# Reordered start-up pipeline of the first RMSNorm: interleaving of squares, roots, scaling, transposes and hi/lo splits across ScalarE, VectorE and TensorE

A Trainium2 kernel in raw Bass, reviewed for correctness before it was run.

## The reference

~~~python
import jax
import jax.numpy as jnp
from jax import lax
import numpy as np
D_MODEL = 1024
BATCH = 1
SEQ = 256
DEPTH = 1
DEC_BATCH = 1
DEC_SEQ = 512
PAST_LEN = 128
RET_HEADS = 8
RET_DK = 64
RET_DV = 64
RET_WIDTH = RET_HEADS * RET_DV
RET_CHUNK = 128
ROPE_BASE = 10000.0
HG_HEADS = 4
HG_DK = 128
HG_DV = 128
HG_KDIM = HG_HEADS * HG_DK
HG_WIDTH = HG_HEADS * HG_DV
HG_CHUNK = 64
HG_SUB = 8
D_FF = 2816
CONV_W = 3
EPS = 1e-6
IN_SPLITS = (RET_HEADS * RET_DK, RET_HEADS * RET_DK, RET_WIDTH, RET_WIDTH,
             HG_KDIM, HG_KDIM, HG_KDIM, HG_WIDTH, HG_WIDTH, D_MODEL, D_MODEL)
D_IN = 2 * RET_HEADS * RET_DK + 2 * RET_WIDTH + 3 * HG_KDIM + 2 * HG_WIDTH + 2 * D_MODEL
F32 = jnp.float32
kernel_name = "hybrid_retention_hgrn2_convffn_encoder"
def rmsnorm(x, w):
    xf = x.astype(F32)
    y = xf * lax.rsqrt(jnp.mean(xf * xf, axis=-1, keepdims=True) + EPS)
    return (y * w.astype(F32)).astype(x.dtype)
def head_rms(o):
    return o * lax.rsqrt(jnp.mean(o * o, axis=-1, keepdims=True) + EPS)
def split_heads(t, n_heads):
    b, l, _ = t.shape
    return t.reshape(b, l, n_heads, -1).transpose(0, 2, 1, 3).astype(F32)
def merge_heads(t):
    b, h, l, d = t.shape
    return t.transpose(0, 2, 1, 3).reshape(b, l, h * d)
def to_chunks(t, c):
    b, h, l, d = t.shape
    return t.reshape(b, h, l // c, c, d)
def flip_seq(t):
    return jnp.flip(t, axis=2)
def rotary(x):
    l, d = x.shape[-2], x.shape[-1]
    half = d // 2
    inv_freq = ROPE_BASE ** (-jnp.arange(half, dtype=F32) / half)
    ang = jnp.arange(l, dtype=F32)[:, None] * inv_freq[None, :]
    cos, sin = jnp.cos(ang), jnp.sin(ang)
    x1, x2 = x[..., :half], x[..., half:]
    return jnp.concatenate([x1 * cos - x2 * sin, x1 * sin + x2 * cos], axis=-1)
def chunk_state_scan(decay, ds):
    def step(s, inp):
        a, d = inp
        return a * s + d, s
    _, prev = lax.scan(step, jnp.zeros(ds.shape[1:], ds.dtype), (decay, ds))
    return prev
def retention_dir(q, k, v, log_gamma, inclusive):
    C = RET_CHUNK
    qc, kc, vc = to_chunks(q, C), to_chunks(k, C), to_chunks(v, C)
    idx = jnp.arange(C, dtype=F32)
    lg = log_gamma[:, None, None]
    diff = idx[:, None] - idx[None, :]
    mask = (diff >= 0) if inclusive else (diff > 0)
    dmat = jnp.where(mask, jnp.exp(jnp.where(mask, diff, 0.0) * lg), 0.0)
    scores = jnp.einsum('bhnid,bhnjd->bhnij', qc, kc) * dmat[None, :, None]
    o_intra = jnp.einsum('bhnij,bhnje->bhnie', scores, vc)
    k_w = kc * jnp.exp((C - 1.0 - idx)[:, None] * lg)[None, :, None]
    ds = jnp.einsum('bhncd,bhnce->bhnde', k_w, vc)
    ds_n = jnp.moveaxis(ds, 2, 0)
    decay = jnp.broadcast_to(jnp.exp(C * log_gamma)[None, None, :, None, None],
                             (ds_n.shape[0], 1, ds_n.shape[2], 1, 1))
    prev = jnp.moveaxis(chunk_state_scan(decay, ds_n), 0, 2)
    q_w = qc * jnp.exp((idx + 1.0)[:, None] * lg)[None, :, None]
    o_cross = jnp.einsum('bhncd,bhnde->bhnce', q_w, prev)
    return (o_intra + o_cross).reshape(v.shape)
def hgrn2_dir(q, k, v, g):
    C, c = HG_CHUNK, HG_SUB
    ns = C // c
    qc, kc, vc, gc = [to_chunks(t, C) for t in (q, k, v, g)]
    b = jnp.cumsum(gc, axis=-2)
    b_last = b[..., -1:, :]
    ds = jnp.einsum('bhncd,bhnce->bhnde', kc * jnp.exp(b_last - b), vc)
    decay = jnp.swapaxes(jnp.moveaxis(jnp.exp(b_last), 2, 0), -1, -2)
    prev = jnp.moveaxis(chunk_state_scan(decay, jnp.moveaxis(ds, 2, 0)), 0, 2)
    o_cross = jnp.einsum('bhncd,bhnde->bhnce', qc * jnp.exp(b), prev)
    sh = qc.shape[:3] + (ns, c, qc.shape[-1])
    qs, ks, bs = qc.reshape(sh), kc.reshape(sh), b.reshape(sh)
    vs = vc.reshape(qc.shape[:3] + (ns, c, vc.shape[-1]))
    b_start = jnp.concatenate([jnp.zeros_like(bs[..., :1, -1:, :]), bs[..., :-1, -1:, :]],
                              axis=-3)
    q_t = qs * jnp.exp(bs - b_start)
    before = jnp.arange(C)[None, :] < (jnp.arange(ns) * c)[:, None]
    rel = b_start - b[..., None, :, :]
    k_t = kc[..., None, :, :] * jnp.where(before[:, :, None], jnp.exp(jnp.minimum(rel, 0.0)), 0.0)
    a_inter = jnp.einsum('bhnaid,bhnajd->bhnaij', q_t, k_t)
    o_inter = jnp.einsum('bhnaij,bhnje->bhnaie', a_inter, vc)
    tri = jnp.arange(c)[:, None] >= jnp.arange(c)[None, :]
    rel_d = bs[..., :, None, :] - bs[..., None, :, :]
    dec = jnp.where(tri[..., None], jnp.exp(jnp.minimum(rel_d, 0.0)), 0.0)
    a_diag = jnp.einsum('bhnaid,bhnajd,bhnaijd->bhnaij', qs, ks, dec)
    o_diag = jnp.einsum('bhnaij,bhnaje->bhnaie', a_diag, vs)
    o_sub = (o_inter + o_diag).reshape(vc.shape)
    return (o_cross + o_sub).reshape(v.shape)
def token_mixer(hn, w_in, lb, w_ret_norm, w_hg_norm, w_ret_up, w_hg_up, w_out):
    dt = hn.dtype
    proj = hn @ w_in
    offsets = np.cumsum(IN_SPLITS)[:-1].tolist()
    rq, rk, rv, rg, hq, hf_fwd, hf_bwd, hi, hg, ga, gb = jnp.split(proj, offsets, axis=-1)
    q = rotary(split_heads(rq, RET_HEADS))
    k = rotary(split_heads(rk, RET_HEADS)) * RET_DK ** -0.5
    v = split_heads(rv, RET_HEADS)
    log_gamma = jnp.log(1.0 - 2.0 ** (-5.0 - jnp.arange(RET_HEADS, dtype=F32)))
    o_ret = (retention_dir(q, k, v, log_gamma, True)
             + flip_seq(retention_dir(flip_seq(q), flip_seq(k), flip_seq(v), log_gamma, False)))
    ret = merge_heads(head_rms(o_ret)) * w_ret_norm.astype(F32) * jax.nn.silu(rg.astype(F32))
    q2 = jax.nn.silu(split_heads(hq, HG_HEADS))
    i2 = split_heads(hi, HG_HEADS)
    def forget(pre, lower):
        f = lower + (1.0 - lower) * jax.nn.sigmoid(pre.astype(F32))
        return split_heads(1.0 - f, HG_HEADS), split_heads(jnp.log(f), HG_HEADS)
    k_f, g_f = forget(hf_fwd, lb[0])
    k_b, g_b = forget(hf_bwd, lb[1])
    o_hg = (hgrn2_dir(q2, k_f, i2, g_f)
            + flip_seq(hgrn2_dir(flip_seq(q2), flip_seq(k_b), flip_seq(i2), flip_seq(g_b))))
    hgo = merge_heads(head_rms(o_hg)) * w_hg_norm.astype(F32) * jax.nn.silu(hg.astype(F32))
    merged = (jax.nn.sigmoid(ga.astype(F32)) * (ret.astype(dt) @ w_ret_up).astype(F32)
              + jax.nn.sigmoid(gb.astype(F32)) * (hgo.astype(dt) @ w_hg_up).astype(F32))
    return merged.astype(dt) @ w_out
def conv_ffn(hn, w_ffn_in, conv_w, conv_b, w_ffn_down):
    dt = hn.dtype
    u, v = jnp.split(hn @ w_ffn_in, 2, axis=-1)
    pad = CONV_W // 2
    up = jnp.pad(u, ((0, 0), (pad, pad), (0, 0)))
    L = u.shape[1]
    uc = conv_b
    for t in range(CONV_W):
        uc = uc + up[:, t:t + L] * conv_w[t]
    return (jax.nn.gelu(uc) * v).astype(dt) @ w_ffn_down
def encode(x, w_in, lower_bounds, w_ret_norm, w_hg_norm, w_ret_up, w_hg_up, w_out,
           norm_mix, norm_ffn, w_ffn_in, conv_w, conv_b, w_ffn_down, norm_final):
    lbs = jnp.cumsum(jax.nn.softmax(lower_bounds.astype(F32), axis=0), axis=0)
    h = x
    for l in range(DEPTH):
        h = h + token_mixer(rmsnorm(h, norm_mix[l]), w_in[l], lbs[l], w_ret_norm[l],
                            w_hg_norm[l], w_ret_up[l], w_hg_up[l], w_out[l])
        h = h + conv_ffn(rmsnorm(h, norm_ffn[l]), w_ffn_in[l], conv_w[l], conv_b[l],
                         w_ffn_down[l])
    return rmsnorm(h, norm_final)
def setup_inputs(seed: int = 0) -> dict:
    key = jax.random.key(seed)
    ks = jax.random.split(key, 16)
    def dense(k, shape, fan_in):
        return jax.random.normal(k, shape, F32) * fan_in ** -0.5
    def gain(k, shape):
        return 1.0 + 0.02 * jax.random.normal(k, shape, F32)
    return {
        "x_prompt": jax.random.normal(ks[0], (BATCH, SEQ, D_MODEL), F32),
        "x_sample": jax.random.normal(ks[1], (DEC_BATCH, DEC_SEQ, D_MODEL), F32),
        "w_in": dense(ks[2], (DEPTH, D_MODEL, D_IN), D_MODEL),
        "lower_bounds": 0.1 * jax.random.normal(ks[3], (DEPTH + 1, 2, HG_KDIM), F32),
        "w_ret_norm": gain(ks[4], (DEPTH, RET_WIDTH)),
        "w_hg_norm": gain(ks[5], (DEPTH, HG_WIDTH)),
        "w_ret_up": dense(ks[6], (DEPTH, RET_WIDTH, D_MODEL), RET_WIDTH),
        "w_hg_up": dense(ks[7], (DEPTH, HG_WIDTH, D_MODEL), HG_WIDTH),
        "w_out": dense(ks[8], (DEPTH, D_MODEL, D_MODEL), D_MODEL),
        "norm_mix": gain(ks[9], (DEPTH, D_MODEL)),
        "norm_ffn": gain(ks[10], (DEPTH, D_MODEL)),
        "w_ffn_in": dense(ks[11], (DEPTH, D_MODEL, 2 * D_FF), D_MODEL),
        "conv_w": dense(ks[12], (DEPTH, CONV_W, D_FF), CONV_W),
        "conv_b": 0.01 * jax.random.normal(ks[13], (DEPTH, D_FF), F32),
        "w_ffn_down": dense(ks[14], (DEPTH, D_FF, D_MODEL), D_FF),
        "norm_final": gain(ks[15], (D_MODEL,)),
    }
def reference(x_prompt, x_sample, w_in, lower_bounds, w_ret_norm, w_hg_norm, w_ret_up,
              w_hg_up, w_out, norm_mix, norm_ffn, w_ffn_in, conv_w, conv_b, w_ffn_down,
              norm_final):
    y_prompt = encode(x_prompt, w_in, lower_bounds, w_ret_norm, w_hg_norm, w_ret_up, w_hg_up,
                      w_out, norm_mix, norm_ffn, w_ffn_in, conv_w, conv_b, w_ffn_down,
                      norm_final)
    y_sample = encode(x_sample, w_in, lower_bounds, w_ret_norm, w_hg_norm, w_ret_up, w_hg_up,
                      w_out, norm_mix, norm_ffn, w_ffn_in, conv_w, conv_b, w_ffn_down,
                      norm_final)
    return (y_prompt, y_sample)
_drawn_inputs = setup_inputs
def setup_inputs(seed=0):
    import zlib
    import numpy as np
    out = dict(_drawn_inputs(seed))
    spreads = {}
    factors = {'lower_bounds': 8.0,
     'w_ret_norm': 28.754,
     'w_hg_norm': 27.09,
     'norm_mix': 3.305,
     'norm_ffn': 14.338,
     'conv_b': 39.736,
     'norm_final': 8.191}
    for name, (base, spread) in spreads.items():
        noise = np.random.default_rng([zlib.crc32(name.encode()), seed]).standard_normal(out[name].shape)
        drawn = base * np.exp(spread * noise) if base else spread * noise
        out[name] = jnp.asarray(drawn.astype(out[name].dtype))
    for name, factor in factors.items():
        out[name] = (out[name] * factor).astype(out[name].dtype)
    return out
~~~

## The kernel before

This version passed the check below.

Parts that the change does not touch are left out, as marked.

~~~python
from contextlib import ExitStack
import numpy as np
import concourse.bass as bass
from concourse import mybir
ALU = mybir.AluOpType
ACT = mybir.ActivationFunctionType
F32 = mybir.dt.float32
F32R = mybir.dt.float32r
U32 = mybir.dt.uint32
P = 128
D = 1024
KD = D // P
NS, NP = 512, 256
T = NS + NP
NT = T // P
GROUPS = ((0, NS), (NS, NP))
HEADS_R, DK_R = 8, 64
PAIRS = HEADS_R // 2
HEADS_H = 4
FF = 2816
NF = FF // P
EPS = 1e-6
STRIP = NS + 3 * P
UNIT = 1024
HALF = T // 2
HK = KD // 2
PIECE = UNIT // 2
U_MIX = 8
U_HG = U_MIX * HEADS_H
U_UP = U_HG + HEADS_H
U_O0 = U_UP + 3 * KD
U_O1 = U_O0 + 4
U_D = U_O1 + 4
UNITS = U_D
NQ = NF // 2
STAGES = ((0, 5, (0, 1)), (5, 9, (2, 3)), (9, 13, (4, 5)), (13, 17, (6, 7)), (17, 22, (8, 9, 10)))
# ... lines 37 to 49 left out
DOWN = [(A11, A12, S2, S1, S3, S4, A22)] * 4 + [(A11, A12, S2, S1, S4, S3, A22)]
DEST = {A11: (0, 0), A12: (0, 0), S2: (0, 1), S1: (1, 1), S3: (1, 1), S4: (0, 1), A22: (1, 0)}
ON_A = (A11, S2, S3, A22)
def down_pair(q):
    return NF + q
ORD, PLACE, FREED, PIECES, SEQ = {}, {}, {}, {}, []
# ... lines 56 to 63 left out
PLACES = _p
BASE = 2 * U_D
for _lo, _hi, _qs in STAGES:
    SEQ += list(range(_lo, _hi)) + [down_pair(_q) for _q in _qs]
LAST_Q = NQ - 1
# ... lines 69 to 77 left out
GATES = (A11, A12, A22, S3, S2, S1, S4)
# ... lines 79 to 88 left out
SUMMED = sorted(((_j, _x) for _j in SEQ[1:] for _x in (S3, S1, A22)), key=lambda f: ready(*f))
THREE_AT = {PLACE[_j, S2] - 2 if _j >= NF else PLACE[_j, A11]: _j for _j in SEQ[2:]}
def gate_form(q, x):
    return 7 * q + GATES.index(x) + 1
AF = NT * D + 7 * 2 * 2 * HALF + 2 * UNIT + 2 * PIECE + 2 * T + T + T + HALF + T + T
REGION = 4 * (AF + 14 * HK * HALF)
TILES2 = (0, 3, 1, 2, 4, 5)
HY = {0: 0, 3: 1, 1: 2, 2: 3, 4: 0, 5: 4}
PLAIN = -1
FORMS = [(0, PLAIN), (1, A22), (1, S1), (1, S2), (1, S3), (1, S4), (2, PLAIN), (3, PLAIN),
         (4, S1), (5, S1), (4, S2), (5, S2), (4, S3), (5, S3), (4, A22), (5, A22), (4, S4), (5, S4)]
FORMS_AT = {1: FORMS[0:1], 2: FORMS[1:4], 3: FORMS[4:7], 4: FORMS[7:8]}
SUMS = (S1, S2, S3, S4)
GATE_SUMS = (S3, S1, S2, S4)
FIRST_SUMS = (S1, S2, S3, A22)
V_MIX, V_FFN, V_GATE, V_CONV, V_LB = 0, 8, 16, 24, 24 + 4 * NF
V_N = V_LB + 16
LEVELS = [1 << i for i in range(9)]
JOBS = ["hoT", "roT", "diag", 1, 2, 4, "hgT", 8, 16, 32, 64, 128, 256, "hgPV", "rvT"]
MERGED = ["roT", "diag", 1, 2, 4, 8, 16, 32, 64]
MOVED = ["hoT", "hgT", 128, 256, "hgPV", "rvT"]
GATED = [0, 1, 2, 4, 5, 6, 3, 7]
# ... lines 111 to 120 left out
def after(eng, sem, value):
    if not isinstance(value, int) or value > 0:
        eng.wait_ge(sem, value)
def at(i):
    return bass.ds(i, 1)
def build(nc, x_s, x_p, units, pairs, vec, w_final, ident_d, masks_d, rot_d, strips_d, y_s, y_p):
    with ExitStack() as ctx:
        def sem(name):
            return ctx.enter_context(nc.semaphore(name))
        def persistent(name, shape, dtype=F32):
            return ctx.enter_context(nc.sbuf_tensor(name, shape, dtype))
        def region(*tensors):
            with ExitStack() as phase:
                return [phase.enter_context(nc.sbuf_tensor(n, s, d)) for n, s, d in tensors]
# ... lines 135 to 137 left out
        vecs = persistent("vecs", [P, V_N])
        hn, x_in, xn, y32, junk = region(
            ("hn", [P, 2, KD, T], F32R),
            ("x_in", [P, NT, D], F32), ("xn0", [P, 2, D], F32), ("y32_0", [P, 2, D], F32), ("junk0", [P, D], F32))
        (_, oT, kdup, _, rot, masks, rgate, qsplit, otok, tree_t, tree_q, tree_k, qh, yc, pt, vT, hv, swp,
         sig, qT, klow, rv, strips, lb, lbt, hstat) = region(
# ... lines 144 to 172 left out
        ps = ctx.enter_context(nc.psum_tensor("ps", [P, 8, 512], F32))
        psf = ps[:].rearrange("p b n -> p (b n)")
        x_ld = [sem(f"x_loaded{t}") for t in range(NT)]
        raw_ld = [sem("raw0_loaded"), sem("raw1_loaded")]
        vec_ld, mix_ld, strip_ld, fin_ld, out_st = sem("vec_loaded"), sem("mix_loaded"), sem("strip_loaded"), sem("fin_loaded"), sem("out_stored")
# ... lines 178 to 219 left out
        FIRST = {S1: sums0[:, A22, 0, :, 2 * P:3 * P], S2: sums0[:, S4, 1, :, 2 * P:3 * P], A22: sums0[:, S4, 0, :, 2 * P:3 * P]}
# ... lines 221 to 228 left out
        BANK_A, BANK_C = (0, 6), 7
# ... lines 230 to 248 left out
        GATE = {A11: ge[:, 0:HALF], A12: cb[:, 0:HALF], A22: cb[:, HALF:T], S3: gs[:, 0, :], S2: gs[:, 1, :],
# ... lines 250 to 291 left out
        def _(sp):
# ... lines 293 to 298 left out
            for t in range(NT):
                sp.dma_start(x_in[:, t, :], xs[t] if t < 4 else xp[t - 4]).then_inc(x_ld[t], 16)
            def mixer_loads(hd):
                for u in range(U_MIX):
# ... lines 303 to 328 left out
                    sp.wait_ge(flo, max(ORD[prior, A12], ORD[prior, S1]) + 1)
                sp.dma_start(raws[b][:, 0, :], pairs[j, 0]).then_inc(pu_ld[b], 16)
                if prior is not None:
                    sp.wait_ge(flo, ORD[prior, S3] + 1)
                sp.dma_start(raws[b][:, 1, 0:PIECE], pairs[j, 1][:, 0:PIECE]).then_inc(pw_ld[b], 16)
                if j == 1:
                    sp.dma_start(seconds[b], pairs[j, 0][:, 0:PIECE]).then_inc(b11_ld, 16)
                    sp.dma_start(fourth, pairs[j, 0][:, PIECE:UNIT]).then_inc(b21_ld, 16)
                if prior is not None:
                    sp.wait_ge(flo, ORD[prior, S4] + 1)
                sp.dma_start(raws[b][:, 1, PIECE:UNIT], pairs[j, 1][:, PIECE:UNIT]).then_inc(pv_ld[b], 16)
            sp.wait_ge(fdone, ORD[NF - 1, S4] + 1)
            sp.dma_start(wfin[:], w_final).then_inc(fin_ld, 16)
            ys = y_s.rearrange("(t p) d -> t p d", p=P)
            yp = y_p.rearrange("(t p) d -> t p d", p=P)
            for t in range(NT):
                sp.wait_ge(out_rdy0, t + 1)
                sp.wait_ge(out_rdy, t + 1)
                sp.dma_start(ys[t] if t < 4 else yp[t - 4], hw[:, t, :]).then_inc(out_st, 16)
            sp.wait_ge(out_st, 16 * NT)
        @blk.scalar
        def _(act):
            act.dma_start(vecs[:], vec).then_inc(vec_ld, 16)
            act.dma_start(ident[:], ident_d).then_inc(vec_ld, 16)
            def split_hi(n, slot):
                after(act, raw_ld[slot % 2], 8 * (n - slot % 2) + 16)
                after(act, unit_done, n - 3)
                act.activation(ring[:, 2 * slot:2 * slot + 2, 0, :], pieces(raw[:, slot % 2, :]), ACT.Copy).then_inc(hi_split, 1)
            def square(src, t, base, out):
                act.drain()
                act.activation(out, src, ACT.Square, accum_out=stat[:, 0, t:t + 1]).then_inc(sq_done, 1)
            def sqrt(t, base):
                act.wait_ge(var_done, base + t + 1)
                act.activation(stat[:, 2, t:t + 1], stat[:, 1, t:t + 1], ACT.Sqrt).then_inc(sd_done, 1)
            def norm_hi(t, base, y):
                act.wait_ge(y_done, base + t + 1)
                act.activation(hn[:, 0, :, t * P:(t + 1) * P], y[:, t % 2, :].rearrange("p (k n) -> p k n", k=KD),
                               ACT.Copy).then_inc(yhi_done, 1)
            act.wait_ge(seeded, 1)
            act.activation(hstat[:, 1, 0:1], hstat[:, 0, 0:1], ACT.Sqrt)
            for t in range(-3, NT):
                if t + 3 < NT:
                    act.wait_ge(x_ld[t + 3], 16)
                    square(x_in[:, t + 3, :], t + 3, 0, junk[:])
                if 0 <= t + 2 < NT:
                    sqrt(t + 2, 0)
                if t >= 0:
                    norm_hi(t, 0, y32)
                if t in (0, 1):
                    split_hi(t, t)
            act.wait_ge(yhi_done, NT)
            act.wait_ge(ylo_done, NT)
            act.dma_start(rot[:], rot_d).then_inc(mix_ld, 16)
            act.dma_start(masks[:], masks_d).then_inc(mix_ld, 16)
            act.wait_ge(lb_max, 1)
            act.activation(lbt[:, 0:2, :], lb[:], ACT.Exp).then_inc(lb_exp, 1)
            def dense(u):
                return ps[:, 2 * (u % 2):2 * (u % 2) + 2, :].rearrange("p b n -> p (b n)")[:, 0:T]
            def pair(j):
                return ps[:, 4 + 2 * (j % 2):6 + 2 * (j % 2), :].rearrange("p b n -> p (b n)")
            def sigmoid(n, i, u):
                act.wait_ge(unit_done, n + 1)
                after(act, sc, i - 2)
                ins = act.activation(sig[:, u % 2, :], dense(u), ACT.Sigmoid)
                ins.then_inc(sg, 1)
                return ins
            def free_dense(u):
                act.drain().then_inc(dfree[u % 2], 1)
            def copy_y(hd, level):
                i = level.bit_length() - 1
                act.wait_ge(k_up, 9 * hd + 1 + i)
                act.wait_ge(mj, jobs_done(hd, "diag" if i == 0 else LEVELS[i - 1]))
                act.activation(strided(yc[:], 0, [[2 * level, T // (2 * level)], [level, 2], [1, level]]),
                               facing(tree_k[:], level, 0, T), ACT.Copy).then_inc(yc_done, 1)
            def swap(hd, u, i):
                act.wait_ge(unit_done, U_MIX * hd + u + 1)
                after(act, rot_done, 2 * hd + i)
                for q in range(4):
                    to = (q ^ 1) * 32
                    ins = act.activation(swp[to:to + 32, :], dense(u)[q * 32:q * 32 + 32, :], ACT.Copy)
                ins.then_inc(swap_done, 1)
            def turn_v(hd, u, job_before):
                act.wait_ge(unit_done, U_MIX * hd + u + 1)
                after(act, mj, job_before)
                act.activation(vT[:], dense(u), ACT.Copy).then_inc(vt_done, 1)
                free_dense(u)
            def move(hd, job):
                act.wait_ge(mj, jobs_done(hd, job))
                src = pair(JOBS.index(job))
                if job == "hgT":
# ... lines 419 to 423 left out
                elif job == "hoT":
                    tile = hd + HEADS_H - 1
                    dst, src, w = (oT[:, tile, :], src[:, 0:T], vecs[:, V_GATE + tile:V_GATE + tile + 1]) if isinstance(hd, int) else (
                        oT[:, at(tile), :], src[:, None, 0:T], vecs[:, bass.ds(V_GATE + tile, 1)])
                    act.activation(dst, src, ACT.Copy, scale=w).then_inc(mv, 1)
                elif job == 128:
                    for off, m in ((P, 0), (NS, 1)):
# ... lines 431 to 455 left out
            def mixer(hd, first):
                n = U_MIX * hd
                if not first:
                    sigmoid(n - 1, 4 * hd, 7)
                split_hi(n + 2, 2)
                sigmoid(n, 4 * hd + 1, 0)
                free_dense(0)
                split_hi(n + 3, 3)
                sigmoid(n + 1, 4 * hd + 2, 1)
                free_dense(1)
                split_hi(n + 4, 0)
                if not first:
                    ret_out(hd - 1)
                    head_sqrt(hd - 1)
                sigmoid(n + 2, 4 * hd + 3, 2)
                split_hi(n + 5, 1)
                if not first:
                    move(hd, "hoT")
                copy_y(hd, 1)
                turn_v(hd, 3, 0 if first else jobs_done(hd - 1, "rvT"))
                copy_y(hd, 2)
                split_hi(n + 6, 2)
                copy_y(hd, 4)
                swap(hd, 4, 0)
                copy_y(hd, 8)
                move(hd, "hgT")
                split_hi(n + 7, 3)
                copy_y(hd, 16)
                copy_y(hd, 32)
                swap(hd, 5, 1)
                copy_y(hd, 64)
                split_hi(n + 8, 0)
                ret_hi(hd)
                turn_v(hd, 6, jobs_done(hd, "hgT"))
                after(act, rpv, 12 * hd)
                move(hd, 128)
                split_hi(n + 9, 1)
                for job in (256, "hgPV", "rvT"):
                    move(hd, job)
# ... lines 495 to 497 left out
            sigmoid(U_HG - 1, 16, 7)
            split_hi(U_HG + 2, 2)
            sigmoid(U_HG, 17, 0)
            split_hi(U_HG + 3, 3)
            sigmoid(U_HG + 1, 18, 1)
            split_hi(U_HG + 4, 0)
            ret_out(PAIRS - 1)
            head_sqrt(PAIRS - 1)
            sigmoid(U_HG + 2, 19, 0)
            split_hi(U_HG + 5, 1)
            move(HEADS_H, "hoT")
            for i, tile in enumerate(GATED):
# ... lines 510 to 516 left out
            with act.Fori(0, 2) as i2:
                for jj in range(4):
                    n = U_UP + 12 * i2 + 3 * jj
                    j = 4 * i2 + jj
                    split_hi(n + 2, (3 * jj + 2) % 4)
                    sigmoid(n, 20 + 2 * j + 1, 0)
                    free_dense(0)
                    split_hi(n + 3, (3 * jj + 3) % 4)
                    sigmoid(n + 1, 20 + 2 * j + 2, 1)
                    free_dense(1)
                    split_hi(n + 4, (3 * jj + 4) % 4)
                    act.wait_ge(m32, j + 1)
                    act.activation(merged[:, 0, at(j), :], tg[:, None, 0, :], ACT.Copy).then_inc(mhi, 1)
            for n in range(U_O0, U_O1):
                split_hi(n + 2, (n + 2) % 4)
            split_hi(U_O1 + 2, 2)
            split_hi(U_O1 + 3, 3)
            def hi_piece(i, x):
                if x in (A11, A12):
# ... lines 536 to 589 left out
            def centre(i):
# ... lines 591 to 598 left out
                act.activation(u2[:, i % 2, HALF:T], bank, ACT.Copy)
                act.activation(cb[:, HALF:T], bank, ACT.Identity, bias=b, scale=w)
                act.activation(cb[:, 0:HALF], u2[:, i % 2, 0:HALF], ACT.Identity, bias=b, scale=w).then_inc(c_done, 1)
            def gelu(i):
                act.wait_ge(conv_done, i + 1)
# ... lines 604 to 691 left out
            for t in range(3):
                act.activation(hw[:, t, early(t)], hw[:, t, early(t)], ACT.Copy, scale=stat[:, 3, t:t + 1]).then_inc(out_rdy0, 1)
            for t in range(3, NT):
                act.wait_ge(h_up, base + 3 * order.index(S3) + t - 3 + 1)
                squares(t, early(t), stat[:, 4, t:t + 1]).then_inc(half_sq, 1)
            for t in range(3, NT):
                act.wait_ge(h_up, base + 18 + t - 3 + 1)
                squares(t, late(t), stat[:, 0, t:t + 1]).then_inc(sq_done, 1)
                act.wait_ge(var_done, 2 * NT + 1 + t - 3 + 1)
                act.activation(stat[:, 2, t:t + 1], stat[:, 1, t:t + 1], ACT.Sqrt).then_inc(sd_done, 1)
                act.wait_ge(root_done, 1 + t - 3 + 1)
                act.wait_ge(weighed, 6 + t - 3 + 1)
                act.activation(hw[:, t, early(t)], hw[:, t, early(t)], ACT.Copy, scale=stat[:, 3, t:t + 1]).then_inc(out_rdy0, 1)
        @blk.vector
        def _(dve):
            def split_lo(n, slot):
                after(dve, hi_split, n + 1)
                dve.tensor_tensor(ring[:, 2 * slot:2 * slot + 2, 1, :], pieces(raw[:, slot % 2, :]),
                                  ring[:, 2 * slot:2 * slot + 2, 0, :].bitcast(F32), ALU.subtract).then_inc(lo_split, 1)
            def variance(t, base):
                dve.wait_ge(sq_done, base + t + 1)
                dve.tensor_scalar(stat[:, 1, t:t + 1], stat[:, 0, t:t + 1], 1.0 / D, EPS, ALU.mult,
                                  ALU.add).then_inc(var_done, 1)
            def scale(src, t, base, out):
                dve.wait_ge(sd_done, base + t + 1)
                dve.reciprocal(stat[:, 3, t:t + 1], stat[:, 2, t:t + 1])
                dve.drain()
                if t >= 2:
                    dve.wait_ge(tr_done, base + t - 1)
                dve.tensor_scalar(out[:, t % 2, :], src, stat[:, 3, t:t + 1], None, ALU.mult).then_inc(xn_done, 1)
            def weigh(t, base, col, bank, y):
                dve.wait_ge(tr_done, base + t + 1)
                y = y[:, t % 2, :].rearrange("p (k n) -> p k n", k=KD)
                dve.tensor_tensor(y,
                                  ps[:, bank:bank + 2, :].rearrange("p b (k n) -> p (b k) n", n=P),
                                  vecs[:, col:col + KD, None].broadcast_to([P, KD, P]), ALU.mult).then_inc(y_done, 1)
            def norm_low(t, base, y):
                dve.wait_ge(yhi_done, base + t + 1)
                y = y[:, t % 2, :].rearrange("p (k n) -> p k n", k=KD)
                dve.tensor_tensor(hn[:, 1, :, t * P:(t + 1) * P], y,
                                  hn[:, 0, :, t * P:(t + 1) * P].bitcast(F32), ALU.subtract).then_inc(ylo_done, 1)
                dve.drain()
            dve.memset(hstat[:, 0, 0:1], 1.0).then_inc(seeded, 1)
            for a in range(2):
                dve.memset(klow[64 - 64 * a:128 - 64 * a, a, :].bitcast(F32), 0.0)
            dve.wait_ge(vec_ld, 32)
            for t in range(-2, NT + 1):
                if t + 2 < NT:
                    variance(t + 2, 0)
                if 0 <= t + 1 < NT:
                    scale(x_in[:, t + 1, :], t + 1, 0, xn)
                if 0 <= t < NT:
                    weigh(t, 0, V_MIX, 4 + 2 * (t % 2), y32)
                if t > 0:
                    norm_low(t - 1, 0, y32)
                if t in (1, 2):
                    split_lo(t - 1, t - 1)
            lrow = vecs[:, V_LB:V_LB + 16].rearrange("p (r c) -> p r c", r=2)
            dve.tensor_tensor(lbt[:, 2, :], lrow[:, 0, :], lrow[:, 1, :], ALU.max)
            dve.drain()
            dve.tensor_tensor(lb[:], lrow, lbt[:, 2:3, :].broadcast_to([P, 2, 8]), ALU.subtract).then_inc(lb_max, 1)
            dve.wait_ge(lb_exp, 1)
            dve.tensor_tensor(lbt[:, 2, :], lbt[:, 0, :], lbt[:, 1, :], ALU.add)
            dve.drain()
            dve.reciprocal(lbt[:, 1, :], lbt[:, 2, :])
            dve.drain()
            dve.tensor_tensor(lb[:, 0, :], lbt[:, 0, :], lbt[:, 1, :], ALU.mult)
            dve.drain()
            dve.tensor_scalar(lb[:, 1, :], lb[:, 0, :], -1.0, 1.0, ALU.mult, ALU.add)
            dve.drain()
            def dense(u):
                return ps[:, 2 * (u % 2):2 * (u % 2) + 2, :].rearrange("p b n -> p (b n)")[:, 0:T]
            def pair(j):
                return ps[:, 4 + 2 * (j % 2):6 + 2 * (j % 2), :].rearrange("p b n -> p (b n)")
            def decay(pr, i):
                a, m = divmod(i, 6)
                dve.wait_ge(rs, 12 * pr + i + 1)
                if i >= 4:
                    dve.wait_ge(rpv, 12 * pr + i - 3)
                width = NS if m < 4 else NP
                c0 = STRIP - NS - P * (m % 4)
                dve.tensor_tensor(pt[:, (i % 4) * NS:(i % 4) * NS + width], ps[:, 4 + i % 2, 0:width],
                                  strips[:, a, c0:c0 + width], ALU.mult).then_inc(rp, 1)
            def ret_gate(i, u):
                dve.wait_ge(sg, i)
                dve.tensor_tensor(rgate[:], dense(u), sig[:, u % 2, :], ALU.mult).then_inc(sc, 1)
                dve.drain().then_inc(dfree[u % 2], 1)
            def hg_gate(hd, u):
                dve.wait_ge(sg, 17 + hd)
                dve.tensor_tensor(sig[:, u % 2, :], dense(u), sig[:, u % 2, :], ALU.mult)
                dve.drain().then_inc(dfree[u % 2], 1)
                dve.wait_ge(mv, moved_to(hd + 1, "hoT"))
                dve.tensor_tensor(oT[:, HEADS_H + hd, :], oT[:, HEADS_H + hd, :], sig[:, u % 2, :], ALU.mult).then_inc(sc, 1)
            groups = ((otok[:, 0, :].rearrange("p (c e) -> p c e", e=P), osq[:, 0, :].rearrange("p (c e) -> p c e", e=P), 0, NT, P),
                      (otok[:, 1, :].rearrange("p (c e) -> p c e", e=DK_R), osq[:, 1, :].rearrange("p (c e) -> p c e", e=DK_R), NT, 3 * NT, DK_R))
            def head_squares(pr):
                dve.wait_ge(sqh, pr + 1)
                for _, square, c0, c1, _ in groups:
                    dve.tensor_reduce(hstat[:, 2, c0:c1], square, mybir.AxisListType.X, ALU.add)
                dve.drain()
                for _, _, c0, c1, width in groups:
# ... lines 793 to 878 left out
            def mixer(hd, first):
                n = U_MIX * hd
                if not first:
                    ret_gate(4 * hd, 7)
                split_lo(n + 2, 2)
                if not first:
                    dve.wait_ge(strip_ld, 16 * hd)
# ... lines 886 to 889 left out
                if not first:
                    for i in range(6, 8):
                        decay(hd - 1, i)
                split_lo(n + 3, 3)
                if not first:
                    for i in range(8, 12):
                        decay(hd - 1, i)
                forget(hd, 1)
                split_lo(n + 4, 0)
                if not first:
                    head_squares(hd - 1)
                    head_norm(hd - 1)
                queries(hd)
                if not first:
                    ret_finish(hd)
                split_lo(n + 5, 1)
                if first:
                    dve.wait_ge(mix_ld, 32)
# ... lines 908 to 910 left out
                merge(hd, 1)
                split_lo(n + 6, 2)
                update(hd, 2)
                merge(hd, 2)
# ... lines 915 to 919 left out
                merge(hd, 8)
                split_lo(n + 7, 3)
                update(hd, 16)
                merge(hd, 16)
# ... lines 924 to 926 left out
                update(hd, 64)
                split_lo(n + 8, 0)
                merge(hd, 64)
                update(hd, 128)
                split_lo(n + 9, 1)
                ret_lo(hd)
            mixer(0, True)
            with dve.Fori(1, HEADS_H) as hd:
                mixer(hd, False)
            ret_gate(16, 7)
            split_lo(U_HG + 2, 2)
            dve.wait_ge(strip_ld, 16 * PAIRS)
            dve.wait_ge(mj, jobs_done(HEADS_H - 1, "rvT"))
# ... lines 940 to 942 left out
            for i in range(6, 8):
                decay(PAIRS - 1, i)
            split_lo(U_HG + 3, 3)
            for i in range(8, 12):
                decay(PAIRS - 1, i)
            hg_gate(1, 1)
            split_lo(U_HG + 4, 0)
            head_squares(PAIRS - 1)
            head_norm(PAIRS - 1)
            hg_gate(2, 2)
            split_lo(U_HG + 5, 1)
            ret_finish(HEADS_H)
            for i, tile in enumerate(GATED):
# ... lines 956 to 961 left out
            with dve.Fori(0, 2) as i2:
                for jj in range(4):
                    n = U_UP + 12 * i2 + 3 * jj
                    j = 4 * i2 + jj
                    split_lo(n + 2, (3 * jj + 2) % 4)
                    split_lo(n + 3, (3 * jj + 3) % 4)
                    split_lo(n + 4, (3 * jj + 4) % 4)
                    dve.wait_ge(sg, 20 + 2 * j + 2)
                    dve.wait_ge(unit_done, n + 3)
# ... lines 971 to 983 left out
            for n in range(U_O0, U_O1):
                split_lo(n + 2, (n + 2) % 4)
            split_lo(U_O1 + 2, 2)
            dve.wait_ge(h_ld, 32)
            for t in range(NT):
                dve.wait_ge(w_done, t + 1)
                residual(t, 0, t)
            split_lo(U_O1 + 3, 3)
            def sum_three(j):
                b = raw_of(j)
# ... lines 994 to 1082 left out
            def gate_lo(i, forms=None):
                q = i // 2
                for x in forms or (GATES[:1] if i % 2 == 0 else GATES[1:]):
                    dve.wait_ge(g_hi, gate_form(q, x))
                    dve.tensor_tensor(gate_place(q, x, 1), GATE[x], gate_place(q, x, 0).bitcast(F32), ALU.subtract).then_inc(g_lo, 1)
# ... lines 1088 to 1125 left out
            for d, (lo, hi, qs) in enumerate(STAGES):
# ... lines 1127 to 1160 left out
                for n, x in enumerate(DOWN[d]):
                    if hi < NF or n < 6:
                        lo_upto(PLACE[down_pair(qs[-1]), x] + 5)
                    if hi < NF:
# ... lines 1165 to 1216 left out
            r = raws[raw_of(0)]
            b11, b21, b12, b22 = (blocks(r[:, a, b * PIECE:b * PIECE + PIECE]) for a in range(2) for b in range(2))
            pool.wait_ge(mlo, KD)
            pool.wait_ge(pu_ld[raw_of(0)], 16)
            pool.wait_ge(pw_ld[raw_of(0)], 16)
            pool.wait_ge(pv_ld[raw_of(0)], 16)
            pool.tensor_tensor(FIRST[S1], b12, b11, ALU.add).then_inc(first_sum, 1)
            pool.wait_ge(first_sum, 1)
            pool.tensor_tensor(FIRST[S2], b22, FIRST[S1], ALU.add).then_inc(first_sum, 1)
            pool.tensor_tensor(b12, b22, b12, ALU.add).then_inc(first_sum, 1)
            pool.wait_ge(first_sum, 2)
            pool.tensor_tensor(FIRST[A22], b21, FIRST[S2], ALU.add).then_inc(first_sum, 1)
            pool.wait_ge(y_done, NT + 2)
            for x in SUMS:
                combine_tokens(pool, 0, x, s_done, 0)
            sum_weights(pool, 1, S3)
            sum_weights(pool, 1, S1)
            b = raw_of(1)
            pool.wait_ge(b11_ld, 16)
            pool.wait_ge(t_sum[S3][b], 16)
            pool.dma_start(seconds[b], raws[b][:, 1, 0:PIECE], accum_op=ALU.add).then_inc(second_sum, 16)
            pool.wait_ge(b21_ld, 16)
            pool.wait_ge(second_sum, 16)
            pool.dma_start(fourth, seconds[b], accum_op=ALU.add).then_inc(t_sum[A22][b], 16)
            for j, x in SUMMED:
                if j > 1:
                    sum_weights(pool, j, x)
        @blk.tensor
        def _(pe):
            def transposes(src, bank, t, base):
                pe.wait_ge(xn_done, base + t + 1)
                for k in range(KD):
                    ins = pe.transpose(ps[:, bank + k // 4, (k % 4) * P:(k % 4 + 1) * P],
                                       src[:, t % 2, k * P:(k + 1) * P], ident[:])
                ins.then_inc(tr_done, 1)
            pe.wait_ge(vec_ld, 32)
            def first_transposes(t):
                if t >= 2:
                    pe.wait_ge(y_done, t - 1)
                transposes(xn, 4 + 2 * (t % 2), t, 0)
            for t in range(4):
                first_transposes(t)
            def passes(out, piece, w0, w1, m, mt, cols, start, stop, stationary_w=True):
                for i, (a, b) in enumerate(((0, 0), (0, 1), (1, 0))):
                    w = ring[:, piece, a, w0:w1]
                    x = m[:, b, mt, cols[0]:cols[1]]
                    ins = pe.matmul(out, w if stationary_w else x, x if stationary_w else w,
                                    start=start and i == 0, stop=stop and i == 2)
                return ins
            def part(n, slot, bank, i):
                if i == 0:
                    pe.wait_ge(lo_split, n + 1)
                (c0, w), ks = (GROUPS[0], range(2 * i, 2 * i + 2)) if i < 4 else (GROUPS[1], range(4 * (i - 4), 4 * (i - 4) + 4))
                for k in ks:
                    ins = passes(ps[:, bank + (i >= 4), 0:w], 2 * slot + k // HK, k % HK * P, k % HK * P + P, hn, k, (c0, c0 + w),
                                 k == 0, k == KD - 1)
                if i == 5:
                    ins.then_inc(unit_done, 1)
            def banks(j):
                return 4 + 2 * (j % 2)
            def score(pr, i):
                a, m = divmod(i, 6)
                c0, w = GROUPS[m // 4]
                if i >= 2:
                    pe.wait_ge(rp, 12 * pr + i - 1)
                pe.matmul(ps[:, 4 + i % 2, 0:w], kdup[:, a, m * P:(m + 1) * P], qsplit[:, a, c0:c0 + w],
                          start=True, stop=False)
                pe.matmul(ps[:, 4 + i % 2, 0:w], klow[:, a, m * P:(m + 1) * P], qsplit[:, a, c0:c0 + w],
                          start=False, stop=True).then_inc(rs, 1)
            def values(pr, i):
                a, m = divmod(i, 6)
                c0, w = GROUPS[m // 4]
                pe.wait_ge(rp, 12 * pr + i + 1)
                for c in range(w // P):
                    col = c * P + 64 * a
                    ins = pe.matmul(ps[:, 6 + m // 4, col:col + 64], pt[:, (i % 4) * NS + c * P:(i % 4) * NS + (c + 1) * P],
                                    rv[:, m * P + 64 * a:m * P + 64 * a + 64], start=a == 0 and m in (0, 4) and c == 0,
                                    stop=m in (3, 5), skip_group_check=True)
                ins.then_inc(rpv, 1)
            def retention_start(pr):
                pe.wait_ge(kq_lo, pr + 1)
# ... lines 1298 to 1347 left out
                                        start=True, stop=True)
                else:
                    i = what.bit_length() - 1
                    pe.wait_ge(q_up, 9 * hd + 1 + i)
                    pe.wait_ge(k_up, 9 * hd + 1 + i)
                    cb_ = what // P
                    for m in range(NT if what == 128 else 4):
                        right = (m // cb_) % 2
                        q0 = (m // (2 * cb_)) * 2 * what + (0 if right else what)
                        ins = pe.matmul(out(m * what, what), tree_k[:, right, m * P:(m + 1) * P],
                                        tree_q[:, 1 - right, q0:q0 + what], start=True, stop=True)
                ins.then_inc(mj, 1)
            WHEN = {(3, 5): "diag", (4, 1): 1, (4, 3): 2, (4, 5): 4, (5, 0): "hgT", (5, 2): 8,
                    (5, 4): 16, (6, 0): 32, (6, 2): 64, (6, 5): 128, (7, 1): 256, (7, 3): "hgPV", (7, 5): "rvT"}
            def mixer_part(hd, first, u, i):
                k = 6 * u + i
                if not first and k == 1:
                    retention_start(hd - 1)
                if not first and 2 <= k < 14:
                    retention_part(hd - 1, k - 2)
                if not first and (u, i) == (3, 2):
                    job(hd, "hoT")
                    job(hd, "roT")
                if u > 3 or (u, i) == (3, 5):
                    if (u, i) in WHEN:
                        job(hd, WHEN[u, i], first)
            def first_units():
                for c in range(NT // 2):
                    for u in range(2):
                        if c == 0:
                            pe.wait_ge(lo_split, u + 1)
                        if u == 0:
                            pe.wait_ge(ylo_done, 2 * c + 2)
                        c0 = 2 * c * P
                        bank = 2 * u + c // 2
                        for k in range(KD):
                            ins = passes(ps[:, bank, c0 % NS:c0 % NS + 2 * P], 2 * u + k // HK, k % HK * P, k % HK * P + P, hn, k,
                                         (c0, c0 + 2 * P), k == 0, k == KD - 1)
                        if c == NT // 2 - 1:
                            ins.then_inc(unit_done, 1)
                        if c == 0:
                            first_transposes(4 + u)
            def mixer(hd, first):
                if first:
                    first_units()
                for u in range(2 if first else 0, U_MIX):
                    after(pe, dfree[u % 2], 4 * hd + u // 2)
                    for i in range(6):
                        part(U_MIX * hd + u, u % 4, 2 * (u % 2), i)
                        mixer_part(hd, first, u, i)
            mixer(0, True)
            with pe.Fori(1, HEADS_H) as hd:
                mixer(hd, False)
            for u in range(HEADS_H):
                pe.wait_ge(dfree[u % 2], 16 + u // 2)
                for i in range(6):
                    part(U_HG + u, u, 2 * (u % 2), i)
                    if (u, i) != (3, 5):
                        mixer_part(HEADS_H, False, u, i)
            with pe.Fori(0, 2) as i2:
                for jj in range(4):
                    n = U_UP + 12 * i2 + 3 * jj
                    j = 4 * i2 + jj
                    for u in range(2):
                        pe.wait_ge(dfree[u], 18 + j)
                        for i in range(6):
                            part(n + u, (3 * jj + u) % 4, 2 * u, i)
                    pe.wait_ge(lo_split, n + 3)
                    pe.wait_ge(glo, KD)
                    pe.wait_ge(upf, j + 1)
                    for kind in range(2):
                        for b, (c0, w) in enumerate(GROUPS):
                            for k in range(4 * kind, 4 * kind + 4):
                                ins = passes(ps[:, 4 + 2 * kind + b, 0:w], 2 * ((3 * jj + 2) % 4) + k // HK, k % HK * P,
                                             k % HK * P + P, gated, k, (c0, c0 + w), k % 4 == 0, k % 4 == 3)
                    ins.then_inc(unit_done, 1)
            def rows(n, k2, m, mt, t, bank, start, stop):
                return passes(ps[:, bank, :], 2 * n % 8 + k2, 0, PIECE, m, mt, (t * P, (t + 1) * P), start, stop, stationary_w=False)
            pe.wait_ge(dfree[0], 26)
            pe.wait_ge(dfree[1], 26)
            for k in range(KD):
                n = U_O0 + k // 2
# ... lines 1430 to 1522 left out
            def down(hi, qs, d, products):
                order, base, q0, q1 = DOWN[d], down_base(d), qs[0], qs[-1]
                for n, x in enumerate(order):
                    last = d == len(STAGES) - 1 and n == 6
                    steps = [(q, t) for t in range(3) for q in qs] if last else [(q, t) for q in qs for t in range(3)]
                    for q, t in steps:
                        if (n > 0 or q > q0) == (products == "first"):
                            continue
                        if t == 0:
# ... lines 1532 to 1544 left out
                        for j, (a, b) in enumerate(((0, 0), (0, 1), (1, 0))):
                            ins = pe.matmul(ps[:, down_bank(hi, x, t), :], gate_place(q, x, b)[:, t * P:(t + 1) * P],
                                            ring[:, p, a, :], start=q == q0 and j == 0 and x in (A11, A12, S1),
                                            stop=q == q1 and j == 2, skip_group_check=True)
                        if q == q1 and (last or t < 2):
                            ins.then_inc(dn, 1)
                        elif t == 2 and not last:
# ... lines 1552 to 1594 left out
def kernel(**inputs):
# ... lines 1596 to 1612 left out
    args = [nc.dram_tensor(k, v.shape, mybir.dt.from_np(v.dtype), kind="ExternalInput").ap() for k, v in arrays.items()]
    outs = [nc.dram_tensor(k, [n, D], F32, kind="ExternalOutput").ap() for k, n in (("y_s", NS), ("y_p", NP))]
# ... lines 1615 to 1618 left out
~~~

## The change

The opening RMSNorm over six token tiles is taken out of its uniform skewed loops and written as explicit per-engine schedules. ScalarE runs its squares further ahead, and VectorE starts on variances and scales before the constant vectors have landed. The hi/lo splits of the first two tiles and weight units come early, so that TensorE can start the first dense units sooner. TensorE issues only three transposes up front and spreads the other three between the first matmul groups.

~~~diff
--- before.py
+++ after.py
@@ -365,18 +365,27 @@
                 act.activation(hn[:, 0, :, t * P:(t + 1) * P], y[:, t % 2, :].rearrange("p (k n) -> p k n", k=KD),
                                ACT.Copy).then_inc(yhi_done, 1)
             act.wait_ge(seeded, 1)
             act.activation(hstat[:, 1, 0:1], hstat[:, 0, 0:1], ACT.Sqrt)
-            for t in range(-3, NT):
-                if t + 3 < NT:
-                    act.wait_ge(x_ld[t + 3], 16)
-                    square(x_in[:, t + 3, :], t + 3, 0, junk[:])
-                if 0 <= t + 2 < NT:
-                    sqrt(t + 2, 0)
-                if t >= 0:
-                    norm_hi(t, 0, y32)
-                if t in (0, 1):
-                    split_hi(t, t)
+            def first_square(t):
+                act.wait_ge(x_ld[t], 16)
+                square(x_in[:, t, :], t, 0, junk[:])
+            first_square(0)
+            for t in range(3):
+                first_square(t + 1)
+                sqrt(t, 0)
+            first_square(4)
+            norm_hi(0, 0, y32)
+            sqrt(3, 0)
+            split_hi(0, 0)
+            norm_hi(1, 0, y32)
+            split_hi(1, 1)
+            first_square(5)
+            sqrt(4, 0)
+            norm_hi(2, 0, y32)
+            sqrt(5, 0)
+            for t in range(3, NT):
+                norm_hi(t, 0, y32)
             act.wait_ge(yhi_done, NT)
             act.wait_ge(ylo_done, NT)
             act.dma_start(rot[:], rot_d).then_inc(mix_ld, 16)
             act.dma_start(masks[:], masks_d).then_inc(mix_ld, 16)
@@ -733,20 +742,35 @@
                 dve.drain()
             dve.memset(hstat[:, 0, 0:1], 1.0).then_inc(seeded, 1)
             for a in range(2):
                 dve.memset(klow[64 - 64 * a:128 - 64 * a, a, :].bitcast(F32), 0.0)
+            def first_scale(t):
+                scale(x_in[:, t, :], t, 0, xn)
+            def first_weigh(t):
+                weigh(t, 0, V_MIX, 4 + 2 * (t % 2), y32)
+            variance(0, 0)
+            for t in range(2):
+                variance(t + 1, 0)
+                first_scale(t)
             dve.wait_ge(vec_ld, 32)
-            for t in range(-2, NT + 1):
-                if t + 2 < NT:
-                    variance(t + 2, 0)
-                if 0 <= t + 1 < NT:
-                    scale(x_in[:, t + 1, :], t + 1, 0, xn)
-                if 0 <= t < NT:
-                    weigh(t, 0, V_MIX, 4 + 2 * (t % 2), y32)
-                if t > 0:
-                    norm_low(t - 1, 0, y32)
-                if t in (1, 2):
-                    split_lo(t - 1, t - 1)
+            first_weigh(0)
+            variance(3, 0)
+            first_scale(2)
+            first_weigh(1)
+            norm_low(0, 0, y32)
+            split_lo(0, 0)
+            norm_low(1, 0, y32)
+            split_lo(1, 1)
+            first_scale(3)
+            first_weigh(2)
+            norm_low(2, 0, y32)
+            for t in (4, 5):
+                variance(t, 0)
+                first_scale(t)
+                first_weigh(t - 1)
+                norm_low(t - 1, 0, y32)
+            first_weigh(5)
+            norm_low(5, 0, y32)
             lrow = vecs[:, V_LB:V_LB + 16].rearrange("p (r c) -> p r c", r=2)
             dve.tensor_tensor(lbt[:, 2, :], lrow[:, 0, :], lrow[:, 1, :], ALU.max)
             dve.drain()
             dve.tensor_tensor(lb[:], lrow, lbt[:, 2:3, :].broadcast_to([P, 2, 8]), ALU.subtract).then_inc(lb_max, 1)
@@ -1253,9 +1277,9 @@
             def first_transposes(t):
                 if t >= 2:
                     pe.wait_ge(y_done, t - 1)
                 transposes(xn, 4 + 2 * (t % 2), t, 0)
-            for t in range(4):
+            for t in range(3):
                 first_transposes(t)
             def passes(out, piece, w0, w1, m, mt, cols, start, stop, stationary_w=True):
                 for i, (a, b) in enumerate(((0, 0), (0, 1), (1, 0))):
                     w = ring[:, piece, a, w0:w1]
@@ -1384,10 +1408,10 @@
                             ins = passes(ps[:, bank, c0 % NS:c0 % NS + 2 * P], 2 * u + k // HK, k % HK * P, k % HK * P + P, hn, k,
                                          (c0, c0 + 2 * P), k == 0, k == KD - 1)
                         if c == NT // 2 - 1:
                             ins.then_inc(unit_done, 1)
-                        if c == 0:
-                            first_transposes(4 + u)
+                        if c == 0 or (c, u) == (1, 0):
+                            first_transposes(3 + 2 * c + u)
             def mixer(hd, first):
                 if first:
                     first_units()
                 for u in range(2 if first else 0, U_MIX):
~~~

## The check

The check is the build for the chip, then a run in the instruction-level simulator with its race detector on. The run must end, and the outputs must be finite and agree with the reference within bounds. The ways it can end:

A. it passes
B. a data race: two accesses to the same memory (SBUF, PSUM or DRAM) that nothing orders, a PSUM bank conflict among them
C. a semaphore race: a wait that different increments can meet, or an increment or clear that is not ordered with a wait and can change what the wait sees
D. deadlock or hang: instructions wait on each other for ever, whether the build finds the cycle, the simulator stops, or the run times out
E. NaN or inf turns up in an output or on the way
F. wrong values: finite, but they differ from the reference by more than the check allows
G. a read of memory that was never written or still holds another tile's data, or an access out of bounds
H. the build refuses the kernel: no space, an operand or instruction that the hardware rules do not allow, or a check of the builder such as low-precision accumulation
I. the chip stops the program with an error

## The review, before the run

**Least trusted place: ScalarE's `sqrt(4, 0)` against VectorE's `norm_low(2, 0, y32)`.** The old loops kept a fixed skew between the engines. The new order is written by hand on each side, so each wait must be matched against the other engine's program order.

ScalarE now issues:
- squares 0–3 with roots 0–2 between them, then square 4
- `norm_hi(0)`, `sqrt(3)`, `split_hi(0, 0)`, `norm_hi(1)`, `split_hi(1, 1)`
- `first_square(5)`, `sqrt(4, 0)`, `norm_hi(2)`, `sqrt(5)`, then `norm_hi` 3–5

VectorE now issues:
- `variance(0)`, `variance(1)`, scale 0, `variance(2)`, scale 1
- weigh 0, `variance(3)`, scale 2, weigh 1
- `norm_low(0)`, `split_lo(0, 0)`, `norm_low(1)`, `split_lo(1, 1)`
- scale 3, weigh 2, `norm_low(2)`
- the loop, whose first instruction is `variance(4, 0)`

**Tracing the counts.**
- `norm_hi(0)` needs `y_done` 1. Weigh 0 supplies it after transpose 0.
- `sqrt(3)` needs `var_done` 4. `variance(3)` sits right after weigh 0, so it is met.
- `norm_hi(1)` needs `y_done` 2. Weigh 1 follows scale 2, which needs `sd_done` 3 and `tr_done` 1. Both are met.
- `norm_low(0)`, `norm_low(1)` and both `split_lo` calls need `yhi_done` 1 and 2 and `hi_split` 1 and 2. All are met.
- Scale 3 needs `sd_done` 4 and `tr_done` 2, and both are met. Weigh 2 needs `tr_done` 3. Transpose 2 waits only for `xn_done` 3 and `y_done` 1, so it is met.
- ScalarE reaches `sqrt(4, 0)`, where `act.wait_ge(var_done, base + t + 1)` asks for 5. Only variances 0–3 have been issued, so the value is 4.
- VectorE reaches `norm_low(2)`, where `dve.wait_ge(yhi_done, base + t + 1)` asks for 3. Only `norm_hi(0)` and `norm_hi(1)` have run, so the value is 2.

The fifth `var_done` comes from `variance(4, 0)`, which lies behind `norm_low(2)` in VectorE's stream. The third `yhi_done` comes from `norm_hi(2)`, which lies behind `sqrt(4, 0)` in ScalarE's stream. Each engine runs its stream in order, and in this phase nothing else increments either semaphore. This is a closed cycle and does not depend on timing.

TensorE can still finish the `c == 0, u == 0` group and transpose 3. It then runs the `u == 1` group and stops in transpose 4 on `xn_done` 5. Scale 4 is also behind the stuck `norm_low(2)`, so nothing downstream breaks the cycle.

The old code avoided this. At trip `t`, VectorE ran `variance(t + 2, 0)` before `norm_low(t - 1, 0, y32)`, so `variance(4)` came before `norm_low(1)`.

**Checked and found safe up to the stall.**
- `xn` slots: scale waits `tr_done` at `t - 1` before overwriting.
- `y32` slots: weigh 2 follows `norm_low(0)`, which waited for `norm_hi(0)` and ends with a drain.
- PSUM banks 4–7: transpose `t` waits `y_done` at `t - 1`, so weigh `t - 2` has finished reading.
- `first_transposes(3 + 2 * c + u)` gives tiles 3, 4 and 5 exactly once each. Transpose 5 follows the `(1, 0)` matmuls, which need only `ylo_done` 4, so TensorE's own order adds no cycle.
- `hn`: the first group waits `ylo_done` 2 and reads tiles 0–1. Later splits write other columns.
- `vecs`: `dve.wait_ge(vec_ld, 32)` still precedes the first weigh. The variances and scales moved ahead of it read only `stat` and `x_in`.
- `junk`: each square begins with `act.drain()`. The `stat` columns are separate per tile.
- The arithmetic and operand shapes are unchanged, so numerics and build legality carry over.

Moving `variance(4, 0)` ahead of `norm_low(2, 0, y32)`, or `norm_hi(2)` ahead of `sqrt(4, 0)`, would break the cycle.

Chances: A 2%, B 1%, C 0.5%, D 95%, E 0.3%, F 0.4%, G 0.4%, H 0.2%, I 0.2%.

Forecast: D

## The result

The version deadlocked.

~~~text
DeadlockException: Deadlock detected!
simulate(): machine quiescent with 47 timeline(s) still parked — deadlock:
  core 0 I-2530: parked on SemWait { wait: SyncWait { sync_type: semaphore, id: 125, ant_name: Some("yhi_done"), wait_mode: sem_ge_imm, wait_value: Some(3), wait_reg: None }, receive_overhead_ns: 7 }
  core 0 I-2531: parked on DeviceAcquire { device: Engine { engine: DVE, component: WAIT_STAGE }, role: OTHER, parts: DeviceParts { mask: 65535, mode: 0 } }
  core 0 I-463: parked on SemWait { wait: SyncWait { sync_type: semaphore, id: 120, ant_name: Some("var_done"), wait_mode: sem_ge_imm, wait_value: Some(5), wait_reg: None }, receive_overhead_ns: 8 }
  core 0 I-465: parked on DeviceAcquire { device: Engine { engine: Activation, component: WAIT_STAGE }, role: OTHER, parts: DeviceParts { mask: 65535, mode: 0 } }
  core 0 I-467: parked on DeviceAcquire { device: Engine { engine: Activation, component: WAIT_STAGE }, role: OTHER, parts: DeviceParts { mask: 65535, mode: 0 } }
  core 0 I-469: parked on DeviceAcquire { device: Engine { engine: Activation, component: WAIT_STAGE }, role: OTHER, parts: DeviceParts { mask: 65535, mode: 0 } }
  core 0 I-471: parked on DeviceAcquire { device: Engine { engine: Activation, component: WAIT_STAGE }, role: OTHER, parts: DeviceParts { mask: 65535, mode: 0 } }
  core 0 I-473: parked on DeviceAcquire { device: Engine { engine: Activation, component: WAIT_STAGE }, role: OTHER, parts: DeviceParts { mask: 65535, mode: 0 } }
  core 0 I-475: parked on DeviceAcquire { device: Engine { engine: Activation, component: WAIT_STAGE }, role: OTHER, parts: DeviceParts { mask: 65535, mode: 0 } }
  core 0 I-4980: parked on SemWait { wait: SyncWait { sync_type: semaphore, id: 157, ant_name: Some("merged_lo"), wait_mode: sem_ge_imm, wait_value: Some(8), wait_reg: None }, receive_overhead_ns: 8 }
  core 0 I-5349: parked on DeviceAcquire { device: Engine { engine: PE, component: WAIT_STAGE }, role: OTHER, parts: DeviceParts { mask: 65535, mode: 0 } }
  core 0 I-5349: parked on SemWait { wait: SyncWait { sync_type: semaphore, id: 122, ant_name: Some("xn_done"), wait_mode: sem_ge_imm, wait_value: Some(5), wait_reg: None }, receive_overhead_ns: 29 }
  core 0 I-5350: parked on DeviceAcquire { device: Engine { engine: PE, component: WAIT_STAGE }, role: OTHER, parts: DeviceParts { mask: 65535, mode: 0 } }
  core 0 I-5351: parked on DeviceAcquire { device: Engine { engine: PE, component: WAIT_STAGE }, role: OTHER, parts: DeviceParts { mask: 65535, mode: 0 } }
[cut]
~~~

## The repair

A later version passed the same check. Against the failing version:

~~~diff
--- before.py
+++ after.py
@@ -374,23 +374,22 @@
                 first_square(t + 1)
                 sqrt(t, 0)
             first_square(4)
             norm_hi(0, 0, y32)
             sqrt(3, 0)
             split_hi(0, 0)
             norm_hi(1, 0, y32)
             split_hi(1, 1)
             first_square(5)
-            sqrt(4, 0)
-            norm_hi(2, 0, y32)
-            sqrt(5, 0)
-            for t in range(3, NT):
+            for t in range(2, NT):
                 norm_hi(t, 0, y32)
+                if t < 4:
+                    sqrt(t + 2, 0)
             act.wait_ge(yhi_done, NT)
             act.wait_ge(ylo_done, NT)
             act.dma_start(rot[:], rot_d).then_inc(mix_ld, 16)
             act.dma_start(masks[:], masks_d).then_inc(mix_ld, 16)
             act.wait_ge(lb_max, 1)
             act.activation(lbt[:, 0:2, :], lb[:], ACT.Exp).then_inc(lb_exp, 1)
             def dense(u):
                 return ps[:, 2 * (u % 2):2 * (u % 2) + 2, :].rearrange("p b n -> p (b n)")[:, 0:T]
             def pair(j):
@@ -756,21 +755,22 @@
             variance(3, 0)
             first_scale(2)
             first_weigh(1)
             norm_low(0, 0, y32)
             split_lo(0, 0)
             norm_low(1, 0, y32)
             split_lo(1, 1)
             first_scale(3)
             first_weigh(2)
+            variance(4, 0)
             norm_low(2, 0, y32)
+            variance(5, 0)
             for t in (4, 5):
-                variance(t, 0)
                 first_scale(t)
                 first_weigh(t - 1)
                 norm_low(t - 1, 0, y32)
             first_weigh(5)
             norm_low(5, 0, y32)
             lrow = vecs[:, V_LB:V_LB + 16].rearrange("p (r c) -> p r c", r=2)
             dve.tensor_tensor(lbt[:, 2, :], lrow[:, 0, :], lrow[:, 1, :], ALU.max)
             dve.drain()
             dve.tensor_tensor(lb[:], lrow, lbt[:, 2:3, :].broadcast_to([P, 2, 8]), ALU.subtract).then_inc(lb_max, 1)
~~~

## Which parts matter

Each of these was run through the same check:

- only the part of the repair at lines 383 to 388 (from `sqrt(4, 0)`) of the failing version: passed the check
- only the part of the repair at lines 765 to 767 (from `norm_low(2, 0, y32)`) of the failing version: passed the check

## Why

**The lines.** On ScalarE the code order is `sqrt(4, 0)`, then `norm_hi(2, 0, y32)`, then `sqrt(5, 0)`, then `norm_hi` for tiles 3 to 5. On VectorE it is `first_weigh(2)`, then `norm_low(2, 0, y32)`, then the loop over `(4, 5)`, whose first instruction is `variance(t, 0)`.

**The counts.**
- `sqrt(4, 0)` waits for `var_done` at 0 + 4 + 1 = 5. The variances of tiles 0 to 3 stand earlier in VectorE's stream, so the semaphore is at 4.
- `norm_low(2, 0, y32)` waits for `yhi_done` at 0 + 2 + 1 = 3. Only `norm_hi(0, 0, y32)` and `norm_hi(1, 0, y32)` stand before `sqrt(4, 0)` in ScalarE's stream, so the semaphore is at 2.

The fifth increment of `var_done` is in `variance(4, 0)`, behind VectorE's blocked wait. The third increment of `yhi_done` is in `norm_hi(2, 0, y32)`, behind ScalarE's blocked wait. Each engine waits for an instruction that the other has not reached.

**The message.** It shows `yhi_done` with `wait_value: Some(3)` and `var_done` with `wait_value: Some(5)`, which are these two waits. The PE entry on `xn_done` with 5 is a victim. Transpose 4 needs scale 4, which stands behind `norm_low(2, 0, y32)`. The entry on `merged_lo` with 8 fits `pool.wait_ge(mlo, KD)`, a later stage. That semaphore's declaration is not printed, so the match rests on name and value.

**A second cycle of the same form stands behind the first.** `sqrt(5, 0)` needs `var_done` at 6. That comes from `variance(5, 0)`, which in the loop follows `norm_low(3, 0, y32)`. That split needs `yhi_done` at 4, from `norm_hi(3, 0, y32)`, which stands behind `sqrt(5, 0)`. No run reached it.

**The repair.** Each of its two parts passed alone, so either is enough and neither is necessary.
- ScalarE part: the loop `for t in range(2, NT):` gives `norm_hi` 2, `sqrt` 4, `norm_hi` 3, `sqrt` 5. `norm_low(2, 0, y32)` can then finish before `variance(4, 0)`, and `norm_low(3, 0, y32)` before `variance(5, 0)`. Both cycles open.
- VectorE part: `variance(4, 0)` moves ahead of `norm_low(2, 0, y32)`, and `variance(5, 0)` ahead of `norm_low` 3. Their squares are issued before `sqrt(4, 0)`, so both roots can proceed with the failing version's ScalarE order.

Both are cures. They reorder calls, each with the wait inside it, and change no wait value, and the outputs agreed with the reference. The change in the transposes, the earlier squares and the moved `dve.wait_ge(vec_ld, 32)` were not touched by the repair and have no part in the fault.

**Not settled.** Moving only one root or one variance was not run. What both parts together gain over one alone is not shown either.

## On a chip

Yes, by inference; no chip run is shown. The Trainium skill's page "TensorE: Matmul & The Clock Gate" says that the ScalarE and VectorE queues are strict FIFO, and "Debugging Trainium Hangs" names an unsatisfiable set of semaphore waits as a cause of hangs. The two waits could therefore never be met, and the run would be expected to end in a timeout.

## The review in hindsight

The forecast was right. The deciding step was to write out both engines' new orders and compare counts at `sqrt(4, 0)` and `norm_low(2, 0, y32)`: `var_done` at 4 against 5, `yhi_done` at 2 against 3. It also predicted TensorE's stop in transpose 4 on `xn_done` 5, which the message shows.

There is one real flaw, in the closing advice: "Moving `variance(4, 0)` ahead of `norm_low(2, 0, y32)`, or `norm_hi(2)` ahead of `sqrt(4, 0)`, would break the cycle." That is true of the first cycle only. The trace ended at the first block and did not go on to the next tile.

With either single move, `sqrt(5, 0)` still stands before `norm_hi(3, 0, y32)` on ScalarE, and `variance(5, 0)` still stands after `norm_low(3, 0, y32)` on VectorE. The kernel would then stop with `var_done` at 5 against 6 and `yhi_done` at 3 against 4 (not run). The printed loop `for t in (4, 5):` shows this, and the repair moves both tiles on either engine.

## What to carry to other kernels

When a uniformly skewed loop is unrolled into separate schedules for several engines, write out each engine's new order side by side. For every wait, find the increment that meets it and everything that stands before that increment in its own stream. If the increment stands behind a wait that needs something behind the first wait, the order is a deadlock, whatever the timing. After finding one such cycle, apply the intended fix on paper and trace on to the end of the section, because the next tile can hold the same cycle.
